# A change to a kernel

A Trainium2 kernel in Tile. Each change is traced through the code before it is run; then its result is given, and at the end why.

## The inputs

From the reference program:

~~~python
D_MODEL = 1024
BATCH = 1
SEQ = 1024
DEPTH = 2
CTX_LEN = 256
GRID_W = 64
MIX_W = D_MODEL
FOURIER_W = MIX_W // 4
FOURIER_GROUPS = 4
FOURIER_GD = FOURIER_W // FOURIER_GROUPS
POOL_W = MIX_W // 4
POOL_WINDOWS = (2, 4, 8, 16)
POOL_GD = POOL_W // len(POOL_WINDOWS)
ATTN_W = MIX_W - FOURIER_W - POOL_W
QK_DIM = 64
V_DIM = 2 * QK_DIM
N_HEADS = ATTN_W // V_DIM
QK_W = N_HEADS * 2 * QK_DIM
Q_BLOCK = 128
ROPE_THETA = 10000.0
EPS = 1e-6
A_OFF = 0
B_OFF = A_OFF + FOURIER_W
Q_OFF = B_OFF + POOL_W
K_OFF = Q_OFF + QK_W
V_OFF = K_OFF + QK_W
G_OFF = V_OFF + ATTN_W
IN_W = G_OFF + MIX_W
kernel_name = "hybrid_fourier_pool_diffattn_dit"
_drawn_inputs = setup_inputs
def setup_inputs(seed: int = 0) -> dict:
    key = jax.random.key(seed)
    ks = jax.random.split(key, 16)
    f32 = jnp.float32
    nrm = lambda k, shape: jax.random.normal(k, shape, dtype=f32)
    return {
        'x': nrm(ks[0], (BATCH, SEQ, D_MODEL)),
        'c': nrm(ks[1], (BATCH, D_MODEL)),
        'ctx': nrm(ks[2], (BATCH, CTX_LEN, D_MODEL)),
        'c_ctx': nrm(ks[3], (D_MODEL,)),
        'norm_g': 1.0 + 0.02 * nrm(ks[4], (DEPTH, D_MODEL)),
        'w_mod': nrm(ks[5], (DEPTH, D_MODEL, 3 * D_MODEL)) * D_MODEL ** -0.5,
        'b_mod': 0.02 * nrm(ks[6], (DEPTH, 3 * D_MODEL)),
        'w_in': nrm(ks[7], (DEPTH, D_MODEL, IN_W)) * D_MODEL ** -0.5,
        'w_fourier': nrm(ks[8], (DEPTH, FOURIER_GROUPS, FOURIER_GD, FOURIER_GD)) * FOURIER_GD ** -0.5,
        'w_pool': nrm(ks[9], (DEPTH, len(POOL_WINDOWS), POOL_GD, POOL_GD)) * POOL_GD ** -0.5,
        'pool_scale': 1.0 + 0.1 * nrm(ks[10], (DEPTH, POOL_W)),
        'qk_norm_g': 1.0 + 0.02 * nrm(ks[11], (DEPTH, 2, QK_DIM)),
        'lam_vecs': 0.1 * nrm(ks[12], (DEPTH, 4, QK_DIM)),
        'subln_g': 1.0 + 0.02 * nrm(ks[13], (DEPTH, V_DIM)),
        'w_out': nrm(ks[14], (DEPTH, MIX_W, D_MODEL)) * MIX_W ** -0.5,
    }
def setup_inputs(seed=0):
    import zlib
    import numpy as np
    out = dict(_drawn_inputs(seed))
    spreads = {}
    factors = {'norm_g': 4.325, 'qk_norm_g': 8.0, 'lam_vecs': 5.691, 'subln_g': 8.0}
    for name, (base, spread) in spreads.items():
        noise = np.random.default_rng([zlib.crc32(name.encode()), seed]).standard_normal(out[name].shape)
        drawn = base * np.exp(spread * noise) if base else spread * noise
        out[name] = jnp.asarray(drawn.astype(out[name].dtype))
    for name, factor in factors.items():
        out[name] = (out[name] * factor).astype(out[name].dtype)
    return out
~~~

## The kernel

This version passes the check below. Parts that the changes do not touch are left out, as marked.

~~~python
import math
import numpy as np
import concourse.bass as bass
import concourse.bacc as bacc
import concourse.tile as tile
from concourse import mybir
from concourse.bass_utils import run_bass_kernel_spmd
F32 = mybir.dt.float32
F32R = mybir.dt.float32r
AF = mybir.ActivationFunctionType
ALU = mybir.AluOpType
AX = mybir.AxisListType
PSUM = bass.MemoryType.PSUM
DRAM = bass.MemoryType.DRAM
D = 1024
SEQ = 1024
CTX = 256
NTOK = SEQ + CTX
KT = D // 128
NH = 4
EPS = 1e-6
MULT, ADD, SUB = ALU.mult, ALU.add, ALU.subtract
GATE_F, IN_A, GATE_P, IN_B, GATE_T0, GATE_T1, IN_K0, IN_K1, IN_Q0, IN_Q1, IN_V0, IN_V1 = range(12)
CHUNK_COL = [2048, 0, 2304, 256, 2560, 2816, 1024, 1280, 512, 768, 1536, 1792]
def build(tc, I, out):
    nc = tc.nc
    pe, act, dve, pool, sp = nc.tensor, nc.scalar, nc.vector, nc.gpsimd, nc.sync
    cpool = tc.alloc_tile_pool(name="const", bufs=1)
    big = tc.alloc_tile_pool(name="big", bufs=28)
    wp = tc.alloc_tile_pool(name="w", bufs=2)
    e2p = tc.alloc_tile_pool(name="e2", bufs=9)
    smp = tc.alloc_tile_pool(name="sm", bufs=12)
    PSP = {}
    drp = tc.alloc_tile_pool(name="dr", bufs=1, space=DRAM)
    cnt = [0]
    def nm(s):
        cnt[0] += 1
        return f"{s}_{cnt[0]}"
    def T5(shape, dt=F32):
        return big.tile(shape, dt, tag="t5", name=nm("t5"))
    def E2(shape=(128, 512), dt=F32):
        return e2p.tile(list(shape), dt, tag="e2", name=nm("e2"))
    def SM(n=1, dt=F32):
        return smp.tile([128, n], dt, tag=f"sm{n}", name=nm("sm"), bufs=16 if n == 1 else 4)
    def ps_phase(which):
        if PSP:
            PSP["pool"].release()
        PSP["pool"] = tc.alloc_tile_pool(name=nm("ps"), bufs=8 if which == "A" else 2, space=PSUM, reuse_waits="tile")
    def PS(dt=F32):
        return PSP["pool"].tile([128, 1536], dt, tag="S", name=nm("S"))
    def PX(dt=F32, n=512):
        return PSP["pool"].tile([128, n], dt, tag="x", name=nm("x"))
    def C(shape, name, dt=F32):
        return cpool.tile(shape, dt, name=name)
    cT = C([128, KT, 2], "cT")
    sp.dma_start(cT, I["cT"])
    ident = C([128, 128], "ident")
# ... lines 58 to 62 left out
    identR = C([128, 128], "identR", F32R)
# ... lines 64 to 66 left out
    mhalf = C([128, 8], "mhalf")
# ... lines 68 to 70 left out
    pooledge = C([128, 2, 16], "pooledge")
    act.dma_start(pooledge, I["pooledge"])
    pscT = C([128, 2, 2], "pscT")
    act.dma_start(pscT, I["pscT"])
    sc = C([128, KT, 2], "sc")
    th = SM(16)
    act.activation(th, cT.rearrange("p k t -> p (k t)"), AF.Tanh, scale=0.5)
    dve.scalar_tensor_tensor(sc.rearrange("p k t -> p (k t)"), th, 1.0, cT.rearrange("p k t -> p (k t)"), ADD, MULT)
    dve.tensor_scalar(sc, sc, 0.5, None, MULT)
    shiftT = [C([128, KT, 2], f"shiftT{l}") for l in range(2)]
    scaleT = [C([128, KT, 2], f"scaleT{l}") for l in range(2)]
    lamneg = [C([128, 1], f"lamneg{l}") for l in range(2)]
# ... lines 83 to 88 stand in the diff
        lam_init = 0.8 - 0.6 * math.exp(-0.3 * l)
        lv = E2([128, 4, 64])
        act.dma_start(lv.rearrange("p a b -> p (a b)"), I["lam"][l:l + 1].partition_broadcast(128)[:, 0, :])
        pr = E2([128, 2, 64])
        dve.tensor_tensor(pr, lv[:, 0:4:2, :], lv[:, 1:4:2, :], MULT)
        s2 = SM(2)
        dve.tensor_reduce(s2, pr, AX.X, ADD)
        act.activation(s2, s2, AF.Exp)
        t = SM(1)
        dve.tensor_tensor(t, s2[:, 1:2], s2[:, 0:1], SUB)
        dve.tensor_scalar(lamneg[l], t, -lam_init, None, ADD)
        sg = E2([128, 128])
        act.dma_start(sg, I["subln"][l:l + 1].partition_broadcast(128)[:, 0, :])
        dve.tensor_scalar(sublnR[l], sg, 0.5 * (1.0 - lam_init), None, MULT)
    def mod_finish(l, k, sh, scl):
        n = sh.shape[1]
        def cols(t, o):
            return t[:, l, o + k:o + k + n].unsqueeze(2).to_broadcast([128, n, 2])
        dve.tensor_tensor(shiftT[l][:, k:k + n, :], sh, cols(bmodT, 0), ADD)
        t = SM(16)
        tv = t.rearrange("p (k t) -> p k t", t=2)[:, 0:n, :]
        dve.tensor_tensor(tv, scl, cols(bmodT, 8), ADD)
        dve.tensor_scalar(tv, tv, 1.0, None, ADD)
        dve.tensor_tensor(scaleT[l][:, k:k + n, :], tv, cols(ngT, 0), MULT)
# ... lines 113 to 119 stand in the diff
    def mod0_mm(k, ws):
        ps = PX()
        psv = ps[:, 0:4].rearrange("p (c t) -> p c t", t=2)
        for i in range(2):
            for kk in range(KT):
                pe.matmul(psv[:, i, :], lhsT=ws[i][:, kk, :], rhs=sc[:, kk, :], start=(kk == 0), stop=(kk == KT - 1))
        mod_finish(0, k, psv[:, 0:1, :], psv[:, 1:2, :])
    def mod_acc(src, c0, sides, res, eng2=None):
        acc = T5([128, 2, 512])
        res.append(acc)
        ws = []
# ... lines 131 to 137 left out
        for kp in range(KT // 2):
            for k in range(2 * kp, 2 * kp + 2):
                for s in sides:
                    a, w, sk = acc[:, s, :], ws[kp][:, k % 2, :], sc[:, k, s:s + 1]
                    if k == 0:
                        dve.tensor_scalar(a, w, sk, None, MULT)
                    else:
                        dve.scalar_tensor_tensor(a, w, sk, a, MULT, ADD)
            if kp + 2 < KT // 2:
                load(kp + 2)
            yield
    def gate_rows(l, src, c0, sides):
        for hf in range(2):
            accs = []
            yield from mod_acc(src, c0 + hf * 512, sides, accs)
# ... lines 153 to 158 stand in the diff
                sp.dma_start(growd[l][s][:, hf * 512:hf * 512 + 512], bm)
    def mod1():
        m1 = C([128, 2, KT, 2], "m1")
        m1v = m1.rearrange("p a k t -> p (a k) t")
# ... lines 163 to 168 stand in the diff
                for s in range(2):
                    pe.matmul(psv[:, ct, s:s + 1], lhsT=accs[0][:, s, ct * 128:ct * 128 + 128],
                              rhs=ones[:, 0:1], start=True, stop=True)
# ... lines 172 to 223 stand in the diff
        for k in range(KT):
            proj_T_k(ps, H, W, ct, ntok, k)
        return ps
    def proj_tok(H, W, npair, post):
        for p in range(npair):
            bank = PX()
            for i in range(2):
                j = 2 * p + i
                n = 0
                for k in range(KT):
                    for hi, wi in ((0, 0), (0, 1), (1, 0)):
                        pe.matmul(bank[:, i * 256:i * 256 + 256], lhsT=H[k][hi][:, j * 128:j * 128 + 128],
                                  rhs=W[wi][:, k, :], start=(n == 0), stop=(n == 3 * KT - 1))
                        n += 1
            post(p, bank)
    def fourier_tabs(l):
        tabs = [E2([128, 4, 128]) for _ in range(5)]
        for i in range(4):
            sp.dma_start(tabs[i], I["dft"][:, i])
        sp.dma_start(tabs[4], I["dftc"])
        return tabs
    def fourier_mix(l, ct):
        cs = E2([128, 4, 128])
        sp.dma_start(cs[:, 0:2, :], I["cd"])
        sp.dma_start(cs[:, 2, :], I["wfb"][l, ct])
        M = T5([128, 3, 256])
        ps = PX()
        for i in range(2):
            pe.matmul(ps[:, i * 128:i * 128 + 128], lhsT=cs[:, i, :], rhs=cs[:, 2, :], start=True, stop=True)
        act.activation(M[:, 0, 0:128], ps[:, 0:128], AF.Copy)
        act.activation(M[:, 0, 128:256], ps[:, 128:256], AF.Copy, scale=-1.0)
        act.activation(M[:, 1, 0:128], ps[:, 128:256], AF.Copy)
        act.activation(M[:, 1, 128:256], ps[:, 0:128], AF.Copy)
        pool.tensor_scalar(M[:, 2, :], M[:, 1, :], -1.0, 0.0, MULT, ADD)
        return M
    def fourier_fft(A, ntok):
        RT = math.sqrt(0.5)
        F = T5([128, 10, 128])
# ... lines 262 to 284 left out
    def fourier_mm(F, M, tabs, gs, ntok):
        zf = T5([128, NTOK])
        nh = 3 if ntok > SEQ else 2
        def part1(half):
            ks = range(half * 4, half * 4 + (4 if half < 2 else 2))
            U = T5([128, 4, 256])
            for kp in range(0, len(ks), 2):
                ps = PX()
                for i in range(2):
                    tm = TERMS[ks[kp + i]]
                    for n, (zi, mi) in enumerate(tm):
                        pe.matmul(ps[:, i * 256:i * 256 + 256], lhsT=F[:, zi, :], rhs=M[:, mi, :],
                                  start=(n == 0), stop=(n == len(tm) - 1))
                act.activation(U[:, kp:kp + 2, :].rearrange("p a b -> p (a b)"), ps, AF.Copy)
            return U
        def part2(half, U):
            py = PX()
            for i in range(4 if half < 2 else 2):
                if half < 2:
                    co, si = tabs[half][:, i, :], tabs[2 + half][:, i, :]
                else:
                    co, si = tabs[4][:, i, :], tabs[4][:, 2 + i, :]
                pe.matmul(py[:, i * 128:i * 128 + 128], lhsT=U[:, i, 0:128], rhs=co, start=True, stop=False)
                pe.matmul(py[:, i * 128:i * 128 + 128], lhsT=U[:, i, 128:256], rhs=si, start=False, stop=True)
            if half < 2:
                def v(t):
                    return t[:, 0:SEQ].rearrange("p (b a) -> p a b", a=8)[:, half * 4:half * 4 + 4, :]
                yv = py.rearrange("p (a b) -> p a b", a=4)
            else:
                def v(t):
                    return t[:, SEQ:NTOK].rearrange("p (b a) -> p a b", a=2)
                yv = py[:, 0:256].rearrange("p (a b) -> p a b", a=2)
            dve.tensor_tensor(v(zf), yv, v(gs), MULT)
        Us = [part1(0)]
        for half in range(nh):
            if half + 1 < nh:
                Us.append(part1(half + 1))
            part2(half, Us[half])
        hi = T5([128, NTOK], F32R)
        lo = T5([128, NTOK], F32R)
# ... lines 325 to 333 stand in the diff
        for c0, L in ((0, SEQ), (SEQ, CTX)):
            if c0 >= ntok:
                continue
            Lp = L + 16
            new = T5 if c0 == 0 else E2
# ... lines 339 to 341 left out
            for q0 in range(0, L, 512):
                m = min(512, L - q0)
                ps = PX()
# ... lines 345 to 355 left out
            for part, t in ((slice(0, 64), s2), (slice(64, 128), s4)):
                ed = SM(16)
                for e0, o in ((8, 0), (L, 8)):
                    dve.tensor_tensor(ed[part, o:o + 8], t[part, e0:e0 + 8], pooledge[part, ct, o:o + 8], MULT)
                    dve.tensor_tensor(ed[part, o:o + 8], ed[part, o:o + 8], u[part, e0:e0 + 8], SUB)
                dve.scalar_tensor_tensor(u[part, 8:8 + L], t[part, 8:8 + L], poolw[part, ct:ct + 1],
                                         u[part, 8:8 + L], MULT, SUB)
                for e0, o in ((8, 0), (L, 8)):
                    dve.tensor_copy(u[part, e0:e0 + 8], ed[part, o:o + 8])
            dve.tensor_tensor(u[:, 8:8 + L], u[:, 8:8 + L], gs[:, c0:c0 + L], MULT)
            zs.append((u, c0, L))
        hi = T5([128, NTOK], F32R)
        lo = T5([128, NTOK], F32R)
        for u, c0, L in zs:
# ... lines 370 to 381 stand in the diff
            for p, (c0, m) in zip(ps, cols(ntokA)):
                act.activation(t[:, c0:c0 + m], p[:, :m], AF.Tanh, scale=0.5)
                dve.scalar_tensor_tensor(g[:, c0:c0 + m], t[:, c0:c0 + m], 1.0, p[:, :m], ADD, MULT)
            return g
        def copy_post(ps):
            t = T5([128, NTOK])
            for p, (c0, m) in zip(ps, cols(ntokA)):
# ... lines 389 to 475 stand in the diff
                    for zi, wi in ((0, 0), (0, 1), (1, 0)):
                        pe.matmul(ps, lhsT=zr[k][zi][:, j * 128:j * 128 + 128], rhs=W[wi][:, k, :],
                                  start=(n == 0), stop=(n == 11))
# ... lines 479 to 493 stand in the diff
                t = E2([128, 8, 64])
# ... lines 495 to 612 stand in the diff
            for m in range(2):
                for f in range(2):
# ... lines 615 to 621 stand in the diff
            j, h = u
            s = st[u]
            k0, nk = rng(j)
            S = PS()
# ... lines 626 to 632 stand in the diff
            nb = SM(1)
            rqs = rq[:, j, 2 * h + m:2 * h + m + 1]
            dve.tensor_scalar(nb, mx, rqs, -1.0, MULT, MULT)
            s["S"] = s.get("S", []) + [(S, nb, rqs)]
        def expo(u, m):
            s = st[u]
            k0, nk = rng(u[0])
            S, nb, rqs = s["S"][m]
            p = T5([128, NTOK])
            ls = SM(1)
            act.activation(p[:, :nk], S[:, :nk], AF.Exp, bias=nb, scale=rqs, accum_out=ls)
            s["p"].append(p)
# ... lines 645 to 662 stand in the diff
            if t0 >= nkt:
                return
            if t0 == 0:
                s["PT"] = T5([128, 10, 128])
            n = min(4, nkt - t0)
            ps = PX()
            for i in range(n):
                pe.transpose(ps[:, i * 128:i * 128 + 128], s["p"][0][:, (t0 + i) * 128:(t0 + i + 1) * 128], ident)
            act.activation(s["PT"][:, t0:t0 + n, :].rearrange("p a b -> p (a b)"), ps[:, :n * 128], AF.Copy)
        def pv(u):
            j, h = u
            s = st[u]
            k0, nk = rng(j)
            kt0, nkt = k0 // 128, nk // 128
            o = PX()
            for t in range(nkt):
                pe.matmul(o[:, 0:128], lhsT=s["PT"][:, t, :], rhs=vv[h][:, kt0 + t, :], start=(t == 0), stop=(t == nkt - 1))
            osq = e2p.tile([128, 128], F32, tag="osq", name=nm("osq"), bufs=1)
# ... lines 681 to 705 stand in the diff
                for zz, wi in ((s["zh"], 0), (s["zh"], 1), (s["zl"], 0)):
                    pe.matmul(ps, lhsT=zz[:, k, :], rhs=Wa[hf][wi][:, k, :], start=(n == 0), stop=(n == 11))
# ... lines 708 to 730 stand in the diff
                p_trans(old, 4)
            if 1 in fin:
                z_trans(fin[1])
            if 2 in fin:
                out_proj(fin[2], 0)
            if 3 in fin:
                out_proj(fin[3], 1)
# ... lines 738 to 754 stand in the diff
def _tables():
    f4 = np.float32
    rows = SEQ // 64
    inv = (f4(10000.0) ** (-np.arange(0, 32, 2, dtype=f4) / f4(32))).astype(f4)
    row = np.repeat(np.arange(rows), 64).astype(f4)
# ... lines 760 to 781 left out
    for b in range(2):
        sl = slice(64 * b, 64 * b + 64)
# ... lines 784 to 789 left out
    for g, w in enumerate((2, 4, 8, 16)):
        ct, p0 = g // 2, 64 * (g % 2)
        lo, hi = w // 2, w - w // 2 - 1
# ... lines 793 to 801 left out
def _layout(x, c, ctx, c_ctx, norm_g, w_mod, b_mod, w_in, w_fourier, w_pool, pool_scale,
            qk_norm_g, lam_vecs, subln_g, w_out):
    A = lambda v: np.asarray(v)
# ... lines 805 to 808 left out
    wm = A(w_mod)
# ... lines 810 to 816 left out
    wi = A(w_in)
    cols = []
    for ch in range(12):
        cc = np.arange(CHUNK_COL[ch], CHUNK_COL[ch] + 256)
        if ch in (IN_K0, IN_K1, IN_Q0, IN_Q1):
            cc = cc.reshape(4, 64)[:, perm].reshape(256)
# ... lines 823 to 825 left out
    for key, src in (("wfb", A(w_fourier)), ("wpb", A(w_pool))):
# ... lines 827 to 839 left out
def kernel(**inputs):
    arrays = _layout(**inputs)
    nc = bacc.Bacc("TRN2", target_bir_lowering=False, num_devices=1)
    I = {k: nc.dram_tensor(f"in_{k}_dram", v.shape, mybir.dt.from_np(v.dtype), kind="ExternalInput").ap()
# ... lines 844 to 849 left out
~~~

## The check

Each version is built for the chip and then run in the instruction-level simulator with its race detector on. The run must end, and the outputs must be finite and agree with the reference within bounds. A version can fail by a data race, a semaphore race, a deadlock, NaN or inf, wrong values, a read of memory that it has not written, or a refusal by the build. The simulator fills memory that was never written with NaN and refuses most reads of bytes that still belong to an earlier tile. Tile gives a tile its slot at its first write; tiles of one tag take their slots in the order in which the code first writes them, while other ready work may be reordered; a deadlock over slots is found when the kernel is built. The race detector takes semaphore waits and drains, with what follows from them, as order. Queue order serves between TensorE's matmuls and transposes, except in the row-tile case below; on another engine it does not order a compute instruction's write after an earlier compute instruction's read, whatever the distance. It also counts as data races, when nothing orders them, two engines on one PSUM bank and 32-partition quadrant, reads included; two matmuls from different row tiles of one tiling mode into one bank and quadrant; and two Pool instructions in which different Q7 cores both read or both write the same 16 partitions, the cores being counted from each operand's start partition. A wait on an engine's compute instruction covers its earlier compute instructions. Most reads of SBUF or PSUM bytes last written under another tensor's name are refused, padding included.

## Change 1, to the kernel above

~~~diff
--- before.py
+++ after.py
@@ -83,6 +83,8 @@
     sublnR = [C([128, 128], f"subln{l}") for l in range(2)]
     xpart = [drp.tile([10, 128, D], F32, name=f"xpart{l}") for l in range(2)]
     x1 = drp.tile([10, 128, D], F32, name="x1")
+    qd = [drp.tile([10, 128, 512], F32, name=f"qd{l}") for l in range(2)]
+    r1 = C([128, 10], "r1")
     gsd = [drp.tile([10, 128, 512], F32, name=f"gsd{l}") for l in range(2)]
     growd = [[drp.tile([128, D], F32, name=f"growd{l}_{t}") for t in range(2)] for l in range(2)]
     def lam_setup(l):
@@ -113,7 +115,7 @@
     def mod0_load(k):
         ws = []
         for i in range(2):
-            w = T5([128, KT, 128]) if i else wp.tile([128, KT, 128], F32, tag="st", name=nm("wm"), bufs=2)
+            w = T5([128, KT, 128])
             sp.dma_start(w, I["wmA"][8 * i + k])
             ws.append(w)
         return ws
@@ -153,6 +155,7 @@
             for s in sides:
                 bm = E2()
                 sp.dma_start(bm, I["bmodg"][l:l + 1, hf * 512:hf * 512 + 512].partition_broadcast(128)[:, 0, :])
+                yield
                 ps = PX()
                 pe.matmul(ps, lhsT=ones, rhs=accs[0][:, s, :], start=True, stop=True)
                 dve.tensor_tensor(bm, ps, bm, ADD)
@@ -163,6 +166,7 @@
         for q in range(4):
             accs = []
             yield from mod_acc(I["wmB"], q * 512, (0, 1), accs)
+            yield
             ps = PX()
             psv = ps[:, 0:8].rearrange("p (c t) -> p c t", t=2)
             for ct in range(4):
@@ -172,52 +176,71 @@
             dve.tensor_copy(m1v[:, 4 * q:4 * q + 4, :], psv)
         mod_finish(1, 0, m1[:, 0], m1[:, 1])
         yield from gate_rows(1, I["wmB"], 2048, (0,))
-    def x_norm(src, j):
+    def x_load(src, j):
         x = T5([128, D])
         sp.dma_start(x, src[j])
+        return x
+    def x_rms(x, r):
         ss = SM(2)
         for hf in range(2):
             sq = E2()
             act.activation(sq, x[:, hf * 512:hf * 512 + 512], AF.Square, accum_out=ss[:, hf:hf + 1])
-        r = SM(1)
         pool.tensor_tensor(r, ss[:, 0:1], ss[:, 1:2], ADD)
         pool.tensor_scalar(r, r, 1.0 / D, EPS, MULT, ADD)
         pool.tensor_tensor(r, r, mhalf[:, 0:1], ALU.pow)
-        dve.tensor_scalar(x, x, r, None, MULT)
-        return x
-    GROUPS = ((2, (8, 9), 1), (0, (0, 1, 2, 3), 0), (1, (4, 5, 6, 7), 0))
-    def h_block(l, k, xn, H):
-        for g, tiles, s in GROUPS:
-            n = 128 * len(tiles)
-            c0 = tiles[0] * 128
-            ps = PX()
-            for i, j in enumerate(tiles):
-                pe.transpose(ps[:, i * 128:i * 128 + 128], xn[j][:, k * 128:k * 128 + 128], ident)
-            hf = E2()
-            dve.tensor_scalar(hf[:, :n], ps[:, :n], scaleT[l][:, k, s:s + 1], shiftT[l][:, k, s:s + 1], MULT, ADD)
-            act.activation(H[k][0][:, c0:c0 + n], hf[:, :n], AF.Copy)
-            eng = dve if g == 2 else pool
-            eng.tensor_tensor(H[k][1][:, c0:c0 + n], hf[:, :n], H[k][0][:, c0:c0 + n].bitcast(F32), SUB)
-    wn = [0]
-    def load_w(src, a, b):
-        hi = wp.tile([128, a, b], F32R, tag="wh", name=nm("wh"))
-        lo = wp.tile([128, a, b], F32R, tag="wl", name=nm("wl"))
-        for hf in range(2):
-            st = wp.tile([128, a // 2, b], F32, tag="st", name=nm("st"), bufs=2)
-            sp.dma_start(st, src[:, hf * (a // 2):(hf + 1) * (a // 2), :])
-            sl = slice(hf * (a // 2), (hf + 1) * (a // 2))
-            act.activation(hi[:, sl, :], st, AF.Copy)
-            wn[0] += 1
-            (pool if wn[0] % 2 else dve).tensor_tensor(lo[:, sl, :], st, hi[:, sl, :].bitcast(F32), SUB)
-        return hi, lo
+    GROUPS = {0: (0, 1, 2, 3), 1: (4, 5, 6, 7), 2: (8, 9)}
+    def h_block(l, k, g, xn, H):
+        tiles = GROUPS[g]
+        s = 1 if g == 2 else 0
+        n = 128 * len(tiles)
+        c0 = tiles[0] * 128
+        ps = PX()
+        for i, j in enumerate(tiles):
+            pe.transpose(ps[:, i * 128:i * 128 + 128], xn[j][:, k * 128:k * 128 + 128], ident)
+        hf = E2()
+        dve.tensor_scalar(hf[:, :n], ps[:, :n], scaleT[l][:, k, s:s + 1], shiftT[l][:, k, s:s + 1], MULT, ADD)
+        act.activation(H[k][0][:, c0:c0 + n], hf[:, :n], AF.Copy)
+        eng = dve if g == 2 else pool
+        eng.tensor_tensor(H[k][1][:, c0:c0 + n], hf[:, :n], H[k][0][:, c0:c0 + n].bitcast(F32), SUB)
+    wsrc = []
+    for l in range(2):
+        wsrc += [(I["w_in"][l, c], 8, 256) for c in (GATE_F, IN_A, GATE_P, IN_B, GATE_T0, GATE_T1)]
+        wsrc += [(I["w_out"][l, 0, hf], 4, 512) for hf in range(2)]
+        wsrc += [(I["w_in"][l, c], 8, 256) for c in (IN_K0, IN_K1, IN_Q0, IN_Q1, IN_V0, IN_V1)]
+        wsrc += [(I["w_out"][l, 1, hf], 4, 512) for hf in range(2)]
+    wst, wready = [], []
+    def w_dma():
+        if wsrc:
+            src, a, b = wsrc.pop(0)
+            sts = []
+            for hf in range(2):
+                st = wp.tile([128, a // 2, b], F32, tag="st", name=nm("st"), bufs=2)
+                sp.dma_start(st, src[:, hf * (a // 2):(hf + 1) * (a // 2), :])
+                sts.append(st)
+            wst.append((sts, a, b))
+    def w_split():
+        if wst:
+            sts, a, b = wst.pop(0)
+            hi = wp.tile([128, a, b], F32R, tag="wh", name=nm("wh"))
+            lo = wp.tile([128, a, b], F32R, tag="wl", name=nm("wl"))
+            for hf, st in enumerate(sts):
+                sl = slice(hf * (a // 2), (hf + 1) * (a // 2))
+                act.activation(hi[:, sl, :], st, AF.Copy)
+                (pool if hf else dve).tensor_tensor(lo[:, sl, :], st, hi[:, sl, :].bitcast(F32), SUB)
+            wready.append((hi, lo))
+    def w_get():
+        w_split()
+        w_dma()
+        return wready.pop(0)
     def cols(ntok):
         return [(c0, min(512, ntok - c0)) for c0 in range(0, ntok, 512)]
-    def proj_T_k(ps, H, W, ct, ntok, k):
+    def proj_T_k(ps, H, W, ct, ntok, k, only=None):
         n = 3 * k
         for wi, hi in ((0, 0), (0, 1), (1, 0)):
             for p, (c0, m) in zip(ps, cols(ntok)):
-                pe.matmul(p[:, :m], lhsT=W[wi][:, k, ct * 128:ct * 128 + 128],
-                          rhs=H[k][hi][:, c0:c0 + m], start=(n == 0), stop=(n == 3 * KT - 1))
+                if only is None or c0 // 512 in only:
+                    pe.matmul(p[:, :m], lhsT=W[wi][:, k, ct * 128:ct * 128 + 128],
+                              rhs=H[k][hi][:, c0:c0 + m], start=(n == 0), stop=(n == 3 * KT - 1))
             n += 1
     def proj_T(H, W, ct, ntok):
         ps = [PX() for _ in cols(ntok)]
@@ -325,9 +348,7 @@
         act.activation(hi[:, :ntok], zf[:, :ntok], AF.Copy)
         pool.tensor_tensor(lo[:, :ntok], zf[:, :ntok], hi[:, :ntok].bitcast(F32), SUB)
         return hi, lo
-    def pooling(l, ct, gs, b, ntok):
-        wpb = E2([128, 128])
-        sp.dma_start(wpb, I["wpb"][l, ct])
+    def pooling(l, ct, wpb, gs, b, ntok):
         psc = SM(1)
         dve.tensor_scalar(psc, pscT[:, l, ct:ct + 1], 0.5, None, MULT)
         zs = []
@@ -370,12 +391,11 @@
             act.activation(hi[:, c0:c0 + L], u[:, 8:8 + L], AF.Copy)
             pool.tensor_tensor(lo[:, c0:c0 + L], u[:, 8:8 + L], hi[:, c0:c0 + L].bitcast(F32), SUB)
         return hi, lo
-    def layer(l, src, dst):
+    def layer(l, src, dst, carry):
         full = l == 0
         ntokA = NTOK if full else SEQ
         npA = ntokA // 256
-        def w_in(chunk):
-            return load_w(I["w_in"][l, chunk], 8, 256)
+        nA = ntokA // 128
         def gate_post(ps):
             t = T5([128, NTOK])
             g = T5([128, NTOK])
@@ -389,87 +409,142 @@
                 act.activation(t[:, c0:c0 + m], p[:, :m], AF.Copy)
             return t
         ps_phase("A")
-        H = [[T5([128, NTOK], F32R) for _ in range(2)] for _ in range(KT)]
-        ws = mod0_load(0) if full else None
-        xn = {}
-        for g, tiles, s in GROUPS:
-            for j in tiles:
-                xn[j] = x_norm(src, j)
-        W = w_in(GATE_F) if not full else None
-        psg = [[PX() for _ in cols(ntokA)] for _ in range(2)]
-        for k in range(KT):
-            if full:
-                mod0_mm(k, ws)
-                if k < KT - 1:
-                    ws = mod0_load(k + 1)
-            h_block(l, k, xn, H)
-            if not full and k > 0:
+        H = [None] * KT
+        def newH(k):
+            if H[k] is None:
+                H[k] = [T5([128, NTOK], F32R) for _ in range(2)]
+        if full:
+            ws, xn = {}, {}
+            for k, js in enumerate(((), (8, 9), (0, 1), (2, 3), (4, 5), (6, 7))):
+                ws[k] = mod0_load(k)
+                for j in js:
+                    xn[j] = x_load(src, j)
+            for k in (6, 7):
+                ws[k] = mod0_load(k)
+            w_dma()
+            def norm(*js):
+                for j in js:
+                    r = SM(1)
+                    x_rms(xn[j], r)
+                    dve.tensor_scalar(xn[j], xn[j], r, None, MULT)
+            mod0_mm(0, ws[0])
+            mod0_mm(1, ws[1])
+            norm(8, 9)
+            mod0_mm(2, ws[2])
+            norm(0, 1)
+            mod0_mm(3, ws[3])
+            norm(2, 3)
+            mod0_mm(4, ws[4])
+            norm(4, 5)
+            mod0_mm(5, ws[5])
+            norm(6, 7)
+            order = ["h0", "m6", "h1", "m7", "w", "h2", "g0", "h3", "g1", "h4", "g2", "h5", "g3", "h6", "g4", "h7", "g5", "g6", "g7"]
+            psg = None
+            for o in order:
+                k = int(o[1:] or 0)
+                if o[0] == "m":
+                    mod0_mm(k, ws[k])
+                elif o[0] == "w":
+                    w_split()
+                    w_dma()
+                    W = wready.pop(0)
+                    psg = [[PX() for _ in cols(ntokA)] for _ in range(2)]
+                elif o[0] == "h":
+                    newH(k)
+                    for g in (2, 0, 1):
+                        h_block(l, k, g, xn, H)
+                else:
+                    for ct in range(2):
+                        proj_T_k(psg[ct], H, W, ct, ntokA, k)
+            w_split()
+            w_dma()
+        else:
+            xn = carry
+            for k in range(KT):
+                newH(k)
+                h_block(l, k, 0, xn, H)
+                if k == 1:
+                    w_split()
+                    w_dma()
+                    W = wready.pop(0)
+            psg = [[PX() for _ in cols(ntokA)] for _ in range(2)]
+            for k in range(KT):
                 for ct in range(2):
-                    proj_T_k(psg[ct], H, W, ct, ntokA, k - 1)
-        if full:
-            W = w_in(GATE_F)
-        for ct in range(2):
-            for k in (range(KT) if full else (KT - 1,)):
-                proj_T_k(psg[ct], H, W, ct, ntokA, k)
+                    proj_T_k(psg[ct], H, W, ct, ntokA, k, (0,))
+                h_block(l, k, 1, xn, H)
+                if k == 1:
+                    w_split()
+                    w_dma()
+            for k in range(KT):
+                for ct in range(2):
+                    proj_T_k(psg[ct], H, W, ct, ntokA, k, (1,))
+                h_block(l, k, 2, xn, H)
+        tabs = fourier_tabs(l)
+        Ms = [fourier_mix(l, ct) for ct in range(2)]
         gF = [gate_post(p) for p in psg]
-        W = w_in(IN_A)
-        Wn = w_in(GATE_P)
-        bg = gate_rows(0, I["wmG"], 0, (0, 1)) if full else iter(())
+        W = w_get()
         FF = []
         for ct in range(2):
             ps = proj_T(H, W, ct, ntokA)
             a = copy_post(ps)
             FF.append(fourier_fft(a, ntokA))
-            for _ in range(8):
-                next(bg, None)
-        W = Wn
-        Wn = w_in(IN_B)
-        tabs = fourier_tabs(l)
+        W = w_get()
         gP, zr = [], []
         for ct in range(2):
-            M = fourier_mix(l, ct)
             gP.append(gate_post(proj_T(H, W, ct, ntokA)))
-            zr.append(fourier_mm(FF[ct], M, tabs, gF[ct], ntokA))
-        for _ in bg:
-            pass
-        W = Wn
-        Wn = w_in(GATE_T0)
+            zr.append(fourier_mm(FF[ct], Ms[ct], tabs, gF[ct], ntokA))
+        wpb = [E2([128, 128]) for _ in range(2)]
+        for ct in range(2):
+            sp.dma_start(wpb[ct], I["wpb"][l, ct])
         lam_setup(l)
-        bb = [copy_post(proj_T(H, W, ct, ntokA)) for ct in range(2)]
+        bg = gate_rows(0, I["wmG"], 0, (0, 1)) if full else iter(())
+        W = w_get()
+        bb = []
+        for ct in range(2):
+            ps = proj_T(H, W, ct, ntokA)
+            for _ in range(3):
+                next(bg, None)
+            bb.append(copy_post(ps))
         def tok_gate(c):
             def post(p, bank):
                 t = E2()
                 act.activation(t, bank, AF.Tanh, scale=0.5)
                 g = E2()
                 dve.scalar_tensor_tensor(g, t, 1.0, bank, ADD, MULT)
-                g2 = E2([128, 4, 128])
-                pool.tensor_tensor(g2, g.rearrange("p (a b) -> p a b", b=128),
+                pool.tensor_tensor(g.rearrange("p (a b) -> p a b", b=128), g.rearrange("p (a b) -> p a b", b=128),
                                    sublnR[l].unsqueeze(1).to_broadcast([128, 4, 128]), MULT)
                 for i in range(2):
-                    sp.dma_start(gsd[l][2 * p + i, :, c * 256:c * 256 + 256],
-                                 g2[:, 2 * i:2 * i + 2, :].rearrange("p a b -> p (a b)"))
+                    sp.dma_start(gsd[l][2 * p + i, :, c * 256:c * 256 + 256], g[:, i * 256:i * 256 + 256])
+                for _ in range(2):
+                    next(bg, None)
             return post
-        W = Wn
-        Wn = w_in(GATE_T1)
+        W = w_get()
         proj_tok(H, W, npA, tok_gate(0))
-        zr.append(pooling(l, 0, gP[0], bb[0], ntokA))
-        W = Wn
-        Wn = load_w(I["w_out"][l, 0, 0], 4, 512)
+        for _ in bg:
+            pass
+        W = w_get()
+        zr.append(pooling(l, 0, wpb[0], gP[0], bb[0], ntokA))
         proj_tok(H, W, npA, tok_gate(1))
-        zr.append(pooling(l, 1, gP[1], bb[1], ntokA))
+        zr.append(pooling(l, 1, wpb[1], gP[1], bb[1], ntokA))
         bg = mod1() if full else iter(())
+        xs = []
+        def r_load(n):
+            if n < 2 * nA:
+                hf, j = divmod(n, nA)
+                x = E2()
+                sp.dma_start(x, src[j][:, hf * 512:hf * 512 + 512])
+                xs.append(x)
+        r_load(0)
+        r_load(1)
         for hf in range(2):
-            W = Wn
-            Wn = load_w(I["w_out"][l, 0, 1], 4, 512) if hf == 0 else w_in(IN_K0)
+            W = w_get()
             sl = slice(hf * 512, hf * 512 + 512)
             grow = []
             for s in range(2 if full else 1):
                 g = E2()
                 sp.dma_start(g, growd[l][s][:, sl])
                 grow.append(g)
-            for j in range(ntokA // 128):
-                x = E2()
-                sp.dma_start(x, src[j][:, sl])
+            for j in range(nA):
                 ps = PX()
                 n = 0
                 for k in range(4):
@@ -479,15 +554,17 @@
                         n += 1
                 t = E2()
                 dve.tensor_tensor(t, ps, grow[0 if j < 8 else 1], MULT)
-                dve.tensor_tensor(x, t, x, ADD)
+                x = xs.pop(0)
+                pool.tensor_tensor(x, t, x, ADD)
+                r_load(hf * nA + j + 2)
                 sp.dma_start(xpart[l][j][:, sl], x)
                 if j % 2:
                     next(bg, None)
         gq = e2p.tile([128, 256], F32, tag="gq", name=nm("gq"), bufs=1)
-        act.dma_start(gq, I["qkg"][l:l + 1].partition_broadcast(128)[:, 0, :])
+        sp.dma_start(gq, I["qkg"][l:l + 1].partition_broadcast(128)[:, 0, :])
         rt = [E2([128, 8, 64]) for _ in range(2)]
-        act.dma_start(rt[0], I["rcos"])
-        act.dma_start(rt[1], I["rsin"])
+        sp.dma_start(rt[0], I["rcos"])
+        sp.dma_start(rt[1], I["rsin"])
         tabs = []
         for qk in range(2):
             for cs in range(2):
@@ -495,118 +572,99 @@
                 o = (qk * 2 + cs) * 64
                 pool.tensor_tensor(t, rt[cs], gq[:, o:o + 64].unsqueeze(1).to_broadcast([128, 8, 64]), MULT)
                 tabs.append(t)
-        def qk_post(qk, c, dstt, rq):
+        rq = smp.tile([128, 10, 8], F32, tag="rq", name=nm("rq"), bufs=1)
+        ks = {}
+        def qk_post(qk, c):
             def post(p, bank):
                 sq = E2()
                 act.activation(sq, bank, AF.Square)
                 ss = SM(8)
                 dve.tensor_reduce(ss, sq.rearrange("p (a b) -> p a b", b=64), AX.X, ADD)
                 pool.tensor_scalar(ss, ss, 1.0 / 64, EPS, MULT, ADD)
+                pool.tensor_tensor(ss, ss, mhalf, ALU.pow)
                 if qk == 0:
-                    r8 = SM(8)
-                    pool.tensor_tensor(r8, ss, mhalf, ALU.pow)
                     pool.tensor_scalar(rq[:, 2 * p:2 * p + 2, 4 * c:4 * c + 4],
-                                       r8.rearrange("p (a b) -> p a b", b=4), 0.125, 0.0, MULT, ADD)
-                else:
-                    pool.tensor_tensor(ss, ss, mhalf, ALU.pow)
+                                       ss.rearrange("p (a b) -> p a b", b=4), 0.125, 0.0, MULT, ADD)
                 b3 = bank.rearrange("p (t m e) -> p t m e", t=2, m=4)
                 t1 = E2([128, 2, 4, 64])
                 if p < 4:
                     cg = tabs[qk * 2][:, 2 * p:2 * p + 2, :].unsqueeze(2).to_broadcast([128, 2, 4, 64])
                     dve.tensor_tensor(t1, b3, cg, MULT)
-                    t2 = E2([128, 2, 4, 64])
+                    t2 = sq.rearrange("p (t m e) -> p t m e", t=2, m=4)
                     for o in range(2):
                         sg = tabs[qk * 2 + 1][:, 2 * p:2 * p + 2, 32 * o:32 * o + 32].unsqueeze(2)
                         dve.tensor_tensor(t2[:, :, :, 32 * o:32 * o + 32], b3[:, :, :, 32 * (1 - o):32 * (1 - o) + 32],
                                           sg.to_broadcast([128, 2, 4, 32]), MULT)
-                    if qk == 1:
-                        pool.tensor_tensor(t1, t1, t2, ADD)
-                    else:
-                        for hh in range(2):
-                            pool.tensor_tensor(
-                                dstt[2 * c + hh][:, 2 * p:2 * p + 2, :].rearrange("p t (m e) -> p t m e", m=2),
-                                t1[:, :, 2 * hh:2 * hh + 2, :], t2[:, :, 2 * hh:2 * hh + 2, :], ADD)
+                    pool.tensor_tensor(t1, t1, t2, ADD)
                 else:
-                    o = qk * 128
-                    g = gq[:, o:o + 64].unsqueeze(1).to_broadcast([128, 8, 64])
+                    g = gq[:, qk * 128:qk * 128 + 64].unsqueeze(1).to_broadcast([128, 8, 64])
                     dve.tensor_tensor(t1.rearrange("p t m e -> p (t m) e"), bank.rearrange("p (a e) -> p a e", e=64), g, MULT)
-                    if qk == 0:
-                        for hh in range(2):
-                            pool.tensor_scalar(
-                                dstt[2 * c + hh][:, 2 * p:2 * p + 2, :].rearrange("p t (m e) -> p t m e", m=2),
-                                t1[:, :, 2 * hh:2 * hh + 2, :], 1.0, 0.0, MULT, ADD)
-                if qk == 1:
-                    sv = ss.rearrange("p (t m) -> p t m", t=2)
-                    for hh in range(2):
-                        dve.tensor_tensor(
-                            dstt[2 * c + hh][:, 2 * p:2 * p + 2, :].rearrange("p t (m e) -> p t m e", m=2),
-                            t1[:, :, 2 * hh:2 * hh + 2, :],
-                            sv[:, :, 2 * hh:2 * hh + 2].unsqueeze(3).to_broadcast([128, 2, 2, 64]), MULT)
+                if qk == 0:
+                    for i in range(2):
+                        sp.dma_start(qd[l][2 * p + i, :, c * 256:c * 256 + 256], t1[:, i].rearrange("p m e -> p (m e)"))
+                else:
+                    dve.tensor_tensor(t1.rearrange("p t m e -> p (t m) e"), t1.rearrange("p t m e -> p (t m) e"),
+                                      ss.unsqueeze(2).to_broadcast([128, 8, 64]), MULT)
+                    for m in range(4):
+                        kd = ks[4 * c + m][:, 2 * p:2 * p + 2, :]
+                        act.activation(kd[:, :, 0:64], t1[:, :, m, :], AF.Copy)
+                        (dve if m % 2 else pool).tensor_tensor(kd[:, :, 64:128], t1[:, :, m, :], kd[:, :, 0:64].bitcast(F32), SUB)
+                for _ in range(2 if qk else 1):
+                    next(bg, None)
             return post
-        kk = [T5([128, 10, 128]) for _ in range(NH)]
         for c in range(2):
-            W = Wn
-            Wn = w_in(IN_K1 if c == 0 else IN_Q0)
-            pk = qk_post(1, c, kk, None)
-            def post(p, bank):
-                pk(p, bank)
-                next(bg, None)
-                next(bg, None)
-            proj_tok(H, W, 5, post)
+            W = w_get()
+            for m in range(4):
+                ks[4 * c + m] = T5([128, 10, 128], F32R)
+            proj_tok(H, W, 5, qk_post(1, c))
+        for c in range(2):
+            W = w_get()
+            proj_tok(H, W, npA, qk_post(0, c))
         for _ in bg:
             pass
-        qq = [T5([128, 10, 128]) for _ in range(NH)]
-        rq = smp.tile([128, 10, 8], F32, tag="rq", name=nm("rq"), bufs=1)
-        for c in range(2):
-            W = Wn
-            Wn = w_in(IN_Q1 if c == 0 else IN_V0)
-            proj_tok(H, W, npA, qk_post(0, c, qq, rq))
         vv = [T5([128, 10, 128]) for _ in range(NH)]
         for c in range(2):
-            W = Wn
-            Wn = w_in(IN_V1) if c == 0 else None
+            W = w_get()
             def post(p, bank):
                 bv = bank.rearrange("p (t h e) -> p t h e", t=2, h=2)
                 for hh in range(2):
                     act.activation(vv[2 * c + hh][:, 2 * p:2 * p + 2, :], bv[:, :, hh, :], AF.Copy)
             proj_tok(H, W, 5, post)
         kT = []
-        for h in range(NH):
-            kts = [T5([128, NTOK], F32R) for _ in range(2)]
-            for half in range(2):
-                ks = T5([128, 5, 2, 128], F32R)
-                kv = kk[h][:, half * 5:half * 5 + 5, :].rearrange("p t (m e) -> p t m e", m=2)
-                dve.tensor_copy(ks[:, :, :, 0:64], kv)
-                pool.tensor_tensor(ks[:, :, :, 64:128], kv, ks[:, :, :, 0:64].bitcast(F32), SUB)
-                for m in range(2):
-                    for j0, n in ((0, 4), (4, 1)):
-                        ps = PX(F32R)
-                        for i in range(n):
-                            pe.transpose(ps[:, i * 128:i * 128 + 128], ks[:, j0 + i, m, :], identR)
-                        o = (half * 5 + j0) * 128
-                        if m:
-                            dve.tensor_copy(kts[m][:, o:o + n * 128], ps[:, :n * 128].bitcast(F32))
-                        else:
-                            act.activation(kts[m][:, o:o + n * 128], ps[:, :n * 128].bitcast(F32), AF.Copy)
-            kT.append(kts)
+        for m in range(8):
+            kt = T5([128, NTOK], F32R)
+            for t0, n in ((0, 4), (4, 4), (8, 2)):
+                ps = PX(F32R)
+                for i in range(n):
+                    pe.transpose(ps[:, i * 128:i * 128 + 128], ks[m][:, t0 + i, :], identR)
+                if (3 * m + t0 // 4) % 2:
+                    dve.tensor_copy(kt[:, t0 * 128:(t0 + n) * 128], ps[:, :n * 128].bitcast(F32))
+                else:
+                    act.activation(kt[:, t0 * 128:(t0 + n) * 128], ps[:, :n * 128].bitcast(F32), AF.Copy)
+            kT.append(kt)
         ps_phase("B")
-        Wa = [load_w(I["w_out"][l, 1, hf], 4, 512) for hf in range(2)]
+        Wa = [w_get()]
+        w_split()
+        w_dma()
+        Wa.append(wready.pop(0))
         grow = [T5([128, D]) for _ in range(2 if full else 1)]
         for s, g in enumerate(grow):
             sp.dma_start(g, growd[l][s])
         st = {}
+        def q_load(j):
+            q = E2()
+            sp.dma_start(q, qd[l][j])
+            gsr = E2()
+            sp.dma_start(gsr, gsd[l][j])
+            st[j] = dict(g=gsr, q=q)
         def q_split(u):
             j, h = u
             qs = e2p.tile([128, 2, 192], F32R, tag="qs", name=nm("qs"), bufs=2)
-            qv = qq[h][:, j, :].rearrange("p (m e) -> p m e", m=2)
+            qv = st[j]["q"][:, h * 128:h * 128 + 128].rearrange("p (m e) -> p m e", m=2)
             dve.tensor_copy(qs[:, :, 0:64], qv)
             dve.tensor_tensor(qs[:, :, 64:128], qv, qs[:, :, 0:64].bitcast(F32), SUB)
             dve.tensor_copy(qs[:, :, 128:192], qs[:, :, 0:64].bitcast(F32))
             st[u] = dict(qs=qs, p=[], l=[])
-            if h == 0:
-                gsr = E2()
-                sp.dma_start(gsr, gsd[l][j])
-                st[j] = dict(g=gsr, z=E2())
         def q_trans(u):
             s = st[u]
             ps = PX(F32R)
@@ -615,7 +673,7 @@
                     o = (m * 2 + f) * 128
                     pe.transpose(ps[:, o:o + 128], s["qs"][:, m, 64 * f:64 * f + 128], identR)
             s["qT"] = E2([128, 4, 128], F32R)
-            dve.tensor_copy(s["qT"].rearrange("p a b -> p (a b)"), ps.bitcast(F32))
+            act.activation(s["qT"].rearrange("p a b -> p (a b)"), ps.bitcast(F32), AF.Copy)
         def rng(j):
             return (SEQ, CTX) if j >= 8 else (0, NTOK)
         def score(u, m):
@@ -626,7 +684,7 @@
             for f in range(2):
                 for c in range(k0, k0 + nk, 512):
                     n = min(512, k0 + nk - c)
-                    pe.matmul(S[:, c - k0:c - k0 + n], lhsT=s["qT"][:, m * 2 + f, :], rhs=kT[h][m][:, c:c + n],
+                    pe.matmul(S[:, c - k0:c - k0 + n], lhsT=s["qT"][:, m * 2 + f, :], rhs=kT[2 * h + m][:, c:c + n],
                               start=(f == 0), stop=(f == 1))
             mx = SM(1)
             dve.tensor_reduce(mx, S[:, :nk], AX.X, ALU.max)
@@ -645,18 +703,21 @@
             s["l"].append(ls)
         def combine(u):
             s = st[u]
-            k0, nk = rng(u[0])
+            nk = rng(u[0])[1]
             p, ll = s["p"], s["l"]
             rec = SM(1)
             dve.reciprocal(rec, ll[1])
             cc = SM(1)
             dve.tensor_scalar(cc, ll[0], lamneg[l], rec, MULT, MULT)
+            cut = min(512, nk)
+            dve.scalar_tensor_tensor(p[0][:, :cut], p[1][:, :cut], cc, p[0][:, :cut], MULT, ADD)
+            if cut < nk:
+                pool.tensor_scalar(p[1][:, cut:nk], p[1][:, cut:nk], cc, 0.0, MULT, ADD)
+                pool.tensor_tensor(p[0][:, cut:nk], p[0][:, cut:nk], p[1][:, cut:nk], ADD)
             le = SM(1)
             pool.tensor_tensor(le, ll[0], ll[0], MULT)
             pool.tensor_scalar(le, le, EPS, 0.0, MULT, ADD)
             s["le"] = le
-            pool.tensor_scalar(p[1][:, :nk], p[1][:, :nk], cc, 0.0, MULT, ADD)
-            pool.tensor_tensor(p[0][:, :nk], p[0][:, :nk], p[1][:, :nk], ADD)
         def p_trans(u, t0):
             s = st[u]
             nkt = rng(u[0])[1] // 128
@@ -681,25 +742,31 @@
             ss = SM(1)
             act.activation(osq, o[:, 0:128], AF.Square, accum_out=ss)
             r = SM(1)
-            dve.scalar_tensor_tensor(r, ss, 1.0 / 128, s["le"], MULT, ADD)
+            pool.tensor_scalar(r, ss, 1.0 / 128, s["le"], MULT, ADD)
             pool.tensor_tensor(r, r, mhalf[:, 0:1], ALU.pow)
-            sl = slice(h * 128, h * 128 + 128)
-            dve.scalar_tensor_tensor(st[j]["z"][:, sl], o[:, 0:128], r, st[j]["g"][:, sl], MULT, MULT)
+            s["o"], s["r"] = o, r
+        def z_out(u):
+            j, h = u
+            s = st[u]
+            g = st[j]["g"][:, h * 128:h * 128 + 128]
+            dve.scalar_tensor_tensor(g, s["o"][:, 0:128], s["r"], g, MULT, MULT)
         def z_trans(j):
             s = st[j]
             ps = PX()
             for h in range(NH):
-                pe.transpose(ps[:, h * 128:h * 128 + 128], s["z"][:, h * 128:h * 128 + 128], ident)
+                pe.transpose(ps[:, h * 128:h * 128 + 128], s["g"][:, h * 128:h * 128 + 128], ident)
             zh = E2([128, 4, 128], F32R)
             zl = E2([128, 4, 128], F32R)
             act.activation(zh.rearrange("p a b -> p (a b)"), ps, AF.Copy)
             dve.tensor_tensor(zl.rearrange("p a b -> p (a b)"), ps, zh.rearrange("p a b -> p (a b)").bitcast(F32), SUB)
             s["zh"], s["zl"] = zh, zl
+        def out_load(j):
+            st[j]["x"] = T5([128, D])
+            sp.dma_start(st[j]["x"], xpart[l][j])
         def out_proj(j, hf):
             s = st[j]
             sl = slice(hf * 512, hf * 512 + 512)
-            xo = E2()
-            sp.dma_start(xo, xpart[l][j][:, sl])
+            x = s["x"]
             ps = PX()
             n = 0
             for k in range(4):
@@ -708,23 +775,38 @@
                     n += 1
             t = E2()
             dve.tensor_tensor(t, ps, grow[1 if j >= 8 else 0][:, sl], MULT)
-            dve.tensor_tensor(xo, t, xo, ADD)
-            sp.dma_start(dst[j][:, sl], xo)
+            pool.tensor_tensor(x[:, sl], t, x[:, sl], ADD)
+            if hf:
+                sp.dma_start(dst[j], x)
+        def tile_rms(j):
+            x_rms(st[j]["x"], r1[:, j:j + 1])
+            if j in (4, 5, 6, 7):
+                dve.tensor_scalar(st[j]["x"], st[j]["x"], r1[:, j:j + 1], None, MULT)
+                kept[j] = st[j]["x"]
+        kept = {}
         units = [(j, h) for j in ((8, 9) if full else ()) + tuple(range(8)) for h in range(NH)]
         N = len(units)
+        q_load(units[0][0])
         q_split(units[0])
         q_trans(units[0])
         q_split(units[1])
-        for i in range(N + 5):
+        for i in range(N + 7):
             cur = units[i] if i < N else None
             old = units[i - 2] if 0 <= i - 2 < N else None
+            prev = units[i - 1] if 0 <= i - 1 < N else None
             nxt = units[i + 1] if i + 1 < N else None
-            fin = {d: units[i - 2 - d][0] for d in (1, 2, 3)
+            fin = {d: units[i - 2 - d][0] for d in range(5)
                    if 0 <= i - 2 - d < N and units[i - 2 - d][1] == NH - 1}
+            if cur and cur[1] == 1 and i + 3 < N:
+                q_load(units[i + 3][0])
+            if old and old[1] == 2:
+                out_load(old[0])
             if old:
                 p_trans(old, 0)
             if cur:
                 score(cur, 0)
+            if prev:
+                combine(prev)
             if nxt:
                 q_trans(nxt)
             if old:
@@ -738,17 +820,30 @@
             if cur:
                 expo(cur, 0)
                 score(cur, 1)
+            if i + 2 < N:
+                q_split(units[i + 2])
             if old:
                 p_trans(old, 8)
                 pv(old)
             if cur:
                 expo(cur, 1)
-                combine(cur)
-            if i + 2 < N:
-                q_split(units[i + 2])
+            if old:
+                z_out(old)
+            if full and 4 in fin:
+                tile_rms(fin[4])
+            if full and i == N + 1:
+                for j in (0, 1, 2, 3):
+                    kept[j] = x_load(dst, j)
+        if full:
+            for j in (0, 1, 2, 3):
+                dve.tensor_scalar(kept[j], kept[j], r1[:, j:j + 1], None, MULT)
+            for j in (8, 9):
+                kept[j] = x_load(dst, j)
+                dve.tensor_scalar(kept[j], kept[j], r1[:, j:j + 1], None, MULT)
+        return kept
     with tc.manual_schedule():
-        layer(0, I["x"], x1)
-        layer(1, x1, out)
+        carry = layer(0, I["x"], x1, None)
+        layer(1, x1, out, carry)
     PSP["pool"].release()
     for p in (drp, smp, e2p, wp, big, cpool):
         p.release()
~~~

### Trace

1. The hunks, in the diff's order.
- `qd` (DRAM [10,128,512] per layer) and `r1` (const [128,10]) are added.
- `mod0_load` takes both weights from tag `t5`.
- `gate_rows` and `mod1` gain a `yield` before their `PX()`.
- `x_norm` splits into `x_load` and `x_rms`; `h_block` takes one group.
- `load_w` becomes a queue: `wsrc` (16 entries a layer), `wst`, `wready`, with `w_dma`, `w_split`, `w_get`. Tags `st`, `wh`, `wl`.
- `proj_T_k` gains `only`; `pooling` receives `wpb`.
- `layer` takes `carry` and has new opening loops; weights come from `w_get`.
- `tok_gate` multiplies in place; residual rows are prefetched by `r_load` (E2).
- `qk_post` sends Q to `qd`, splits K into eight `ks`; `kT` becomes eight tiles.
- Phase B: `Wa` comes from the queue; `q_load`, `z_out`, `out_load`, `tile_rms`, `kept` are new, and `combine` moves one trip later.

2. New DRAM and const names. `qd[l][2*p+i]` is written for columns `c*256:c*256+256`, c = 0 and 1, p up to npA-1, so rows 0 to 9 in layer 0 and 0 to 7 in layer 1. `q_load(j)` reads only j in `units`, which are 0 to 9 and 0 to 7. Each is written first. `r1[:, j:j+1]` is written by `tile_rms(fin[4])`. The last unit has index 39 and `fin[4]` reads `units[i-6]`, so i = 45 serves it; `range(N + 7)` ends at 46. All ten columns are written before the scaling after the loop. This closes on the line `for i in range(N + 7):`.

3. Tag `t5`, 28 slots, opening of layer 0. First writes: eight `mod0_load` calls give 16, the ten x tiles give 26, `newH(0)` gives 28. Does `newH(1)` block? `mod0_mm(0..5)` stands before the `order` loop, so 12 slots have their last reader already emitted. H ends at 16 beside 10 x tiles, 26 in all.

4. Tag `t5`, later. At the V projections: H 16, `ks` 8, `vv` 4, exactly 28, after `for _ in bg: pass` has ended `mod1`. Then H is released and `kT` takes 8. In phase B: kT 8, vv 4, grow 2, `p` tiles of three units about 5, PT 1, x 2, kept at most 4: 26. Layer 1 opens with kept 10 and H 16. No excess here.

5. PSUM in the opening. In layer 0 psg holds 6 of 8 `x` slots and `h_block` rotates through 2. In layer 1 psg is 4, and `only=(0,)` then `(1,)` touch different tiles, each starting at k = 0 with n = 0. The count ends at `3 * KT - 1` in each. H columns 512 to 1023 are written in `h_block(l, k, 1, ...)` before the `(1,)` loop reads them. Closed.

6. The weight queue, by hand. `wp` has `bufs=2`; `wh` and `wl` are made without an override, so two slots each. Numbers are indices in `wsrc`.
- Opening: `w_dma()` gives wst=[0].
- Step "w": split 0, DMA 1, pop 0. wst=[1], wready=[].
- After the order loop: `w_split()` makes wready=[1]; `w_dma()` makes wst=[2].
- First `w_get` (IN_A): split 2 takes the slot of 0, whose projections are all emitted. DMA 3, pop 1, wready=[2].
- Each later `w_get` splits one beyond the chunk it pops, into the slot of the chunk before. GATE_P pops 2 and splits 3 into 1's slot; 1's projections stand before it.

7. Calls of `w_get` before phase B: IN_A, GATE_P, IN_B, T0, T1, w_out twice, K twice, Q twice, V twice: 13. They pop 1 to 13 and split 2 to 14. The pops match `wsrc`: 6 and 7 are the first w_out halves, 8 to 13 are K0, K1, Q0, Q1, V0, V1. After V1, wready=[14] and wst=[15]. Entry 14 is `w_out[l,1,0]`, already in a `wh` slot.

8. Phase B:
`Wa = [w_get()]`, `w_split()`, `w_dma()`, `Wa.append(wready.pop(0))`.
`w_get` splits 15 into the slot of V1 (13), whose readers stand before; it issues the DMA of 16 and pops 14. Now wready=[15], wst=[16]. Is `wst` empty at the second `w_split()`? It is not: `wsrc` spans both layers, so 16 is layer 1's GATE_F. `w_split()` makes a third `hi` and `lo` with 14 and 15 both held. `pop(0)` then returns 15, so `Wa` = [14, 15], the right weights; the fault would be in slots only.

9. When are 14 and 15 released? Their readers are `rhs=Wa[hf][wi][:, k, :]` in `out_proj`, called at `fin[2]` and `fin[3]` for every j, the last at i near 43 and 44. The tile `hi` of 16 gets its slot at its first write, `act.activation(hi[:, sl, :], st, AF.Copy)`, which must wait until 14's last `out_proj`.

10. Does later work need the ScalarE queue? After the split, `q_trans` writes `qT` by `act.activation(s["qT"]..., AF.Copy)`; `score` reads `qT`; `expo` is also on ScalarE. The Trainium skill's page on PSUM states that the ScalarE queue is strict FIFO. With the instructions kept in the order written, the chain closes: Copy of 16 waits for the last matmul on `Wa[0]`; that matmul needs `zh`, written on ScalarE after `q_trans`, `expo` and `pv`, all behind the Copy of 16. That is a cycle over the `wh` slots.

11. Could a scheduler put the waiting Copy after the ready work? Both layers run inside `with tc.manual_schedule():`. Its body is not printed; its name and the hand-interleaved order point to code order being kept. If work were reordered, the slot would be freed at the end of layer 0 and this cycle would be avoided, so this is the one uncertain link.

12. The layer 1 opening in the same account. Arriving with wready=[16], wst=[17], the first `k == 1` splits 17 and pops 16, leaving wready=[17]. The second `k == 1`, inside the `(0,)` loop, splits 18 while 16 is still needed by the `(1,)` loop and 17 by IN_A. That is a third `wh` tile again. The Copies of `h_block(l, k, 1)` for k = 2 to 7 stand behind it on ScalarE, and the `(1,)` matmuls with 16 need them. A second cycle of the same form follows, which shows that layer 1's opening expects wready to be empty there.

13. Remaining places, briefly. Pool operands in `x_rms`, `pool.tensor_tensor(x[:, sl], t, x[:, sl], ADD)`, `combine` and `pool.tensor_scalar(r, ss, 1.0 / 128, s["le"], MULT, ADD)` are SBUF tiles; the PSUM reads stay on `dve` and `act`. `r1` adds 64 bytes a partition, 40 of them data. `t2 = sq.rearrange(...)` overwrites `sq` after `tensor_reduce` on the same engine has read it, a dependency that Tile tracks. `kept[j]` is scaled after its store to `dst[j]`, again a tracked write after read. Nothing there fails earlier than step 10.

14. Weighing. The slot cycle over `wh` at the start of phase B in layer 0 comes first, and follows on every run if code order is kept; the layer 1 cycle repeats it. A deadlock over slots is found at build. The forecast is a deadlock, with the reordering latitude of step 11 as the remaining doubt.

Verdict before the run: it deadlocks (chance of passing: 6 in 100).

### Result

The version deadlocked.

~~~text
DeadlockException: Deadlock detected!
Tile st_633_5024 (needed by I-5025, InstDMACopy from kernel.py::218) is waiting for a slot of tag 'st' of pool 'w' (bufs=2); all of that tag's slots are held by st_629_5014, st_630_5016.
Tile wh_631_5018 (needed by I-5020, InstActivation from kernel.py::228) is waiting for a slot of tag 'wh' of pool 'w' (bufs=2); all of that tag's slots are held by wh_585_4603, wh_627_5008.
If the tiles on a line above must be live at the same time, raise bufs= for their tag or give some of them another tag.
  line 941, in kernel: with tile.TileContext(nc) as tc:
~~~

## Trying a fix

Step 8 found it: wh_585 and wh_627 are entries 14 and 15, wh_631 is entry 16, and st_633 is entry 17 waiting behind 16's st_629 and st_630. Dropping phase B's extra split and DMA also empties wready, curing step 12's second cycle.

~~~diff
--- before.py
+++ after.py
@@ -645,6 +645,4 @@
         ps_phase("B")
         Wa = [w_get()]
-        w_split()
-        w_dma()
         Wa.append(wready.pop(0))
         grow = [T5([128, D]) for _ in range(2 if full else 1)]
~~~

Phase B of layer 0 ends with wready empty and wst=[16]. Layer 1 then splits 16, later 17, and w_get splits 18 after 16's projections, so two slots suffice. Its phase B splits 31 and pops 30 and 31. The remaining risk lies in code behind the deadlock: phase B peaks near 8 of 9 E2 tiles and stays under 28 t5 tiles by count, while races and values there are untested. Chance of passing: 85 in 100.

The patched version passed the check.

The run confirms that both slot waits are gone and that layer 1's opening builds with the queue as phase B now leaves it; the patched version was not run on a chip. The patch cures the fault. It gives up only fetching entry 17 and splitting entry 16 before layer 1; the early load of 16, made by `w_get()`, stays. The change's other hunks passed together, none tested alone.

## Why change 1 failed

The deciding rule comes from the code and the message: two `wh` slots cannot hold three live tiles when the third, written earlier in code order, blocks the work that frees one. The slots of 14 and 15 are freed only by the last `out_proj` calls, whose inputs need later ScalarE and SP work.

Before the change, `Wn` was `None` after the last V chunk and phase B called `load_w` exactly twice, so no weight of layer 1 was split while `Wa` was held.

On a chip. The build stops while the instructions are being ordered, so no program exists and nothing reaches a chip.

The trace in hindsight. Steps 6 to 10 decided it: the count of pops and splits, then the third `wh` tile behind two live ones.

Step 4 is false at "kept at most 4": `kept` holds tiles 4 to 7 and, from `i == N + 1`, also 0 to 3, so 8 by the loop's end. No overflow follows, since the last `score` on `kT` is at i = 39.

Step 11 rested on a guess about `manual_schedule`; the result settles that the waiting Copy was not moved past the work it blocks. Step 10 names only the ScalarE wait; the message adds the `st` wait of a load issued by SP.

Step 12's second cycle was never reached by the failing build. The patched version lacks it: it enters layer 1 with `wready` empty and `wst` at 16.

To carry over. When a load helper becomes a prefetch queue with a fixed slot count, number the entries and step `pop`, split and DMA across every call, including where two entries stay live together and where one layer hands over to the next. A split beyond the live ones needs a slot whose last reader can finish without that split and without the work kept behind it; a last reader written before the split meets this when it does not itself wait on the split.
